# A change to a kernel

A Trainium2 kernel in Tile. Each change is traced through the code before it is run; then its result is given, and at the end why.

## The inputs

From the reference program:

~~~python
D_MODEL = 1024
BATCH = 1
SEQ = 1024
DEPTH = 2
MEM_LEN = 256
BRANCH_WIDTH = D_MODEL // 2
N_BRANCH = 3
DA_QK_DIM = 64
DA_V_DIM = 2 * DA_QK_DIM
DA_WIDTH = BRANCH_WIDTH
DA_HEADS = DA_WIDTH // DA_V_DIM
DA_QK_WIDTH = 2 * DA_HEADS * DA_QK_DIM
RW_HEAD = 64
RW_WIDTH = BRANCH_WIDTH
RW_HEADS = RW_WIDTH // RW_HEAD
RW_DECAY_LORA = 64
RW_AAA_LORA = 64
RW_SHIFT_WIDTH = 3 * RW_WIDTH + RW_DECAY_LORA + RW_AAA_LORA
MU_SPLITS = (RW_WIDTH, 2 * RW_WIDTH, 3 * RW_WIDTH, 3 * RW_WIDTH + RW_DECAY_LORA)
CA_HEADS = 4
CA_WIDTH = BRANCH_WIDTH
CA_HEAD_DIM = CA_WIDTH // CA_HEADS
ROPE_THETA = 500000.0
ROPE_FRAC = 4
Q_BLOCK = 128
NORM_EPS = 1e-6
GN_EPS = 64e-5
IN_SIZES = (
    DA_QK_WIDTH, DA_QK_WIDTH, DA_WIDTH, DA_WIDTH,
    RW_WIDTH, RW_WIDTH, RW_WIDTH, RW_DECAY_LORA, RW_AAA_LORA,
    RW_WIDTH,
    CA_WIDTH, CA_WIDTH,
    N_BRANCH * D_MODEL,
)
IN_WIDTH = sum(IN_SIZES)
IN_SPLITS = tuple(sum(IN_SIZES[:i + 1]) for i in range(len(IN_SIZES) - 1))
def setup_inputs(seed: int = 0) -> dict:
    key = jax.random.key(seed)
    ks = jax.random.split(key, 24)
    L = DEPTH
    n = lambda k, shape, s: s * jax.random.normal(k, shape, jnp.float32)
    return {
        'x': n(ks[0], (BATCH, SEQ, D_MODEL), 1.0),
        'mem': n(ks[1], (BATCH, MEM_LEN, D_MODEL), 1.0),
        'norm_g': 1.0 + n(ks[2], (L, D_MODEL), 0.05),
        'mem_norm_g': 1.0 + n(ks[3], (L, D_MODEL), 0.05),
        'w_in': n(ks[4], (L, D_MODEL, IN_WIDTH), D_MODEL ** -0.5),
        'w_mem_kv': n(ks[5], (L, D_MODEL, 2 * CA_WIDTH), D_MODEL ** -0.5),
        'da_q_norm': 1.0 + n(ks[6], (L, DA_QK_DIM), 0.05),
        'da_k_norm': 1.0 + n(ks[7], (L, DA_QK_DIM), 0.05),
        'da_lambda': n(ks[8], (L, 4, DA_QK_DIM), 0.1),
        'da_subln': 1.0 + n(ks[9], (L, DA_V_DIM), 0.05),
        'rw_mu': jax.random.uniform(ks[10], (L, RW_SHIFT_WIDTH), jnp.float32),
        'rw_w0': -3.0 + n(ks[11], (L, RW_WIDTH), 1.0),
        'rw_w_up': n(ks[12], (L, RW_DECAY_LORA, RW_WIDTH), 0.1),
        'rw_a0': n(ks[13], (L, RW_WIDTH), 0.1),
        'rw_a_up': n(ks[14], (L, RW_AAA_LORA, RW_WIDTH), RW_AAA_LORA ** -0.5),
        'rw_k_k': 0.85 + n(ks[15], (L, RW_WIDTH), 0.05),
        'rw_k_a': 1.0 + n(ks[16], (L, RW_WIDTH), 0.05),
        'rw_r_k': n(ks[17], (L, RW_HEADS, RW_HEAD), 0.1),
        'rw_ln_g': 1.0 + n(ks[18], (L, RW_WIDTH), 0.05),
        'rw_ln_b': n(ks[19], (L, RW_WIDTH), 0.02),
        'ca_q_norm': 1.0 + n(ks[20], (L, CA_HEAD_DIM), 0.05),
        'ca_k_norm': 1.0 + n(ks[21], (L, CA_HEAD_DIM), 0.05),
        'w_branch': n(ks[22], (L, N_BRANCH, BRANCH_WIDTH, D_MODEL), BRANCH_WIDTH ** -0.5),
        'w_out': n(ks[23], (L, D_MODEL, D_MODEL), D_MODEL ** -0.5),
    }
def setup_inputs(seed=0):
    import zlib
    import numpy as np
    out = dict(_drawn_inputs(seed))
    spreads = {}
    factors = {'mem_norm_g': 8.0,
     'da_q_norm': 3.146,
     'da_k_norm': 3.028,
     'da_lambda': 3.619,
     'da_subln': 3.262,
     'rw_a0': 3.156,
     'rw_k_k': 3.698,
     'rw_ln_b': 6.058,
     'ca_q_norm': 8.0,
     'ca_k_norm': 8.0}
    for name, (base, spread) in spreads.items():
        noise = np.random.default_rng([zlib.crc32(name.encode()), seed]).standard_normal(out[name].shape)
        drawn = base * np.exp(spread * noise) if base else spread * noise
        out[name] = __import__('jax').numpy.asarray(drawn.astype(out[name].dtype))
    for name, factor in factors.items():
        out[name] = (out[name] * factor).astype(out[name].dtype)
    return out
~~~

## The kernel

This version passes the check below. Parts that the changes do not touch are left out, as marked.

~~~python
import math
from contextlib import ExitStack
from itertools import islice
import numpy as np
import concourse.bass as bass
import concourse.tile as tile
from concourse import mybir
from concourse._compat import with_exitstack
F32 = mybir.dt.float32
F32R = mybir.dt.float32r
BF16 = mybir.dt.bfloat16
I32 = mybir.dt.int32
AF = mybir.ActivationFunctionType
ALU = mybir.AluOpType
AX = mybir.AxisListType
P = 128
S = 1024
D = 1024
DEPTH = 2
NK = D // P
M = 256
NT = S // P
C = 64
EPS = 1e-6
# ... lines 25 to 27 left out
T_DAQ, T_DAK, T_DAV, T_DAZ = 0, 4, 8, 12
# ... lines 29 to 31 left out
_sizes = dict(g=8, mg=8, mu=13, w0=4, a0=4, kk=4, ka=4, rk=4, lg=4, lb=4,
              caq=1, cak=1, daq=1, dak=1, sub=1)
PC, _o = {}, 0
for _k, _n in _sizes.items():
    PC[_k] = (_o, _o + _n)
    _o += _n
NPAR = _o
_csizes = dict(ident=128, bones=128, mask=128)
CC, _o = {}, 0
for _k, _n in _csizes.items():
    CC[_k] = (_o, _o + _n)
    _o += _n
NCON = _o
# ... lines 45 to 51 stand in the diff
def constants():
    c = np.zeros((P, NCON), np.float32)
    def part(name):
        return c[:, CC[name][0]:CC[name][1]]
    part("ident")[:] = np.eye(P)
    blk = np.arange(P) // 64
    part("bones")[:] = blk[:, None] == blk[None, :]
    att = np.zeros((P, 2 * S + P), np.float32)
    s = np.arange(64)[:, None]
    t = np.arange(64)[None, :]
    m = np.concatenate([s <= t, s < t], axis=1)
    part("mask")[:] = np.concatenate([m, m], axis=0)
    att[:, 2 * S:] = np.where(np.arange(P)[:, None] >= np.arange(P)[None, :], 0.0, NEG)
    inv = (np.float32(1.0) / (np.float32(500000.0) ** (np.arange(0, 16, 2, dtype=np.float32) / np.float32(16)))).astype(np.float32)
    ang = (np.arange(S, dtype=np.float32)[None, :] * inv[:, None]).astype(np.float32).astype(np.float64)
    att[:, :S] = 1.0
    for b in (0, 8, 64, 72):
        att[b:b + 8, :S] = np.cos(ang)
        att[b:b + 8, S:2 * S] = np.sin(ang) if b % 64 else -np.sin(ang)
    return c, att
def layout(inp):
# ... lines 73 to 79 left out
    def twice(a):
        return np.concatenate([a, a], axis=1)[:, :, None]
    lam = np.broadcast_to(f["da_lambda"].reshape(L, 1, 256), (L, P, 256))
    par = np.concatenate([
# ... lines 84 to 86 left out
        twice(f["da_q_norm"]), twice(f["da_k_norm"]), f["da_subln"][:, :, None]], axis=2)
# ... lines 88 to 103 left out
def trunk(ctx, tc, io, out, layers=DEPTH, dump=None):
    nc = tc.nc
    PSUM, DRAM = bass.MemoryType.PSUM, bass.MemoryType.DRAM
    cp = ctx.enter_context(tc.tile_pool(name="cp", bufs=1))
    lp = ctx.enter_context(tc.tile_pool(name="lp", bufs=1))
    hp = ctx.enter_context(tc.tile_pool(name="hp", bufs=1))
    wp = ctx.enter_context(tc.tile_pool(name="wp", bufs=2))
    tp = ctx.enter_context(tc.tile_pool(name="tp", bufs=2))
    dp = ctx.enter_context(tc.tile_pool(name="dp", bufs=1, space=DRAM))
    pj = ctx.enter_context(tc.tile_pool(name="pj", bufs=2, space=PSUM))
    pa = ctx.enter_context(tc.tile_pool(name="pa", bufs=2, space=PSUM))
    pu = ctx.enter_context(tc.tile_pool(name="pu", bufs=1, space=PSUM))
    pg = ctx.enter_context(tc.tile_pool(name="pg", bufs=3, space=PSUM))
# ... lines 117 to 135 left out
    def ttv(o, a, b, op, eng=None):
        (eng or nc.vector).tensor_tensor(o, a, b, op=op)
    def stt(o, a, s, b, op0, op1):
        nc.vector.scalar_tensor_tensor(o, a, s, b, op0=op0, op1=op1)
# ... lines 140 to 142 left out
    def rsqrt(o, ms, n, scale, eps, post=1.0, tag="rs"):
        v = tp.tile([P, 16], F32, name="rs_v", tag=tag + "_v")[:, :n]
        t = tp.tile([P, 16], F32, name="rs_t", tag=tag + "_t")[:, :n]
        i = tp.tile([P, 16], I32, name="rs_i", tag=tag + "_i")[:, :n]
        nc.vector.tensor_scalar(v, ms, scale, eps, op0=ALU.mult, op1=ALU.add)
        nc.vector.tensor_scalar(i, v.bitcast(I32), 1, None, op0=ALU.arith_shift_right)
        nc.vector.tensor_scalar(i, i, -1, 0x5F3759DF, op0=ALU.mult, op1=ALU.add)
        y = i.bitcast(F32)
        for k in range(3):
            ttv(t, y, y, ALU.mult)
            stt(t, t, -0.5, v, ALU.mult, ALU.mult)
            if k < 2:
                stt(y, t, 1.5, y, ALU.add, ALU.mult)
            else:
                stt(o, t, 1.5, y, ALU.add, ALU.mult)
        if post != 1.0:
            nc.vector.tensor_scalar(o, o, post, None, op0=ALU.mult)
    def weight(src, eng=None, wp=wp):
        raw = wp.tile([P, 8 * P], F32, name="w_raw", tag="w_raw", bufs=2)
# ... lines 162 to 174 left out
    def half(h):
        return slice(h * 512, h * 512 + 512)
    def project(h, l, j, take, eng=None):
        w = weight(io["w_in"][l, j], eng)
        for hf in range(2):
            ps = pj.tile([P, 512], F32, name="ps_pj", tag="pj")
            product(ps, w, h, NK, slice(0, P), half(hf))
            taken(take, hf, ps)
    later = []
    def taken(take, hf, ps):
        old = later[:]
# ... lines 186 to 189 left out
        for n, then in old:
# ... lines 191 to 195 left out
    def put_off(then, n=1):
        later.append((n, then))
    def in_steps(gen, n=2):
        def then():
            if next(gen, then) is not then:
                put_off(then, n)
        put_off(then)
    def run_later():
        while later:
            later.pop(0)[1]()
    def transpose(o, i):
        nc.tensor.transpose(o, i, ident)
    def token_sums(ps, sq, n, rhs, first=True, last=True):
# ... lines 209 to 212 left out
    def token_sums3(mp, ss, sq, rhs, bufs=2, eng=None):
# ... lines 214 to 217 left out
        def sums(first, ss=ss):
# ... lines 219 to 233 left out
    def pcol(l, name, i=0):
        return par[:, l, PC[name][0] + i:PC[name][0] + i + 1]
    y_d = dp.tile([3, 4, P, S], F32, name="y_d")
    z_d = dp.tile([3, 4, P, S], F32, name="z_d")
# ... lines 238 to 261 left out
        m = lp.tile([P, 13 + 8 + 8 + 4 + 8 + 8], F32, name="misc", tag="misc")
# ... lines 263 to 281 left out
        nc.vector.tensor_scalar(q["sub"], pc("sub"), 1.0 - lam_init, None, op0=ALU.mult)
# ... lines 283 to 288 left out
        nc.vector.tensor_reduce(e2, pr, axis=AX.X, op=ALU.add)
# ... lines 290 to 299 left out
    def memory_norm(kb, mp, mt):
# ... lines 301 to 307 left out
        ss = pg.tile([P, 512], F32, name="ps_ss", tag="g")
# ... lines 309 to 322 left out
    def memory_store(mp, l, kv, r2, gqk):
        for jj in range(2):
            sq = mp.tile([P, 512], F32, name="sq", bufs=2)
            nc.scalar.activation(sq, kv[:, jj * 2:jj * 2 + 2, :].rearrange("p j m -> p (j m)"), AF.Square)
            if jj == 0:
                first = sq
        yield
        ss = pg.tile([P, 512], F32, name="ps_ss", tag="g")
# ... lines 331 to 334 left out
        ttv(rv, ss[:, :8].rearrange("p (j t) -> p j t", t=2), r2[:, 2:4].unsqueeze(1).to_broadcast([P, 4, 2]), ALU.mult)
        rsqrt(r, r, 8, 1.0 / P, EPS)
        ttv(rv, rv, r2[:, 0:2].unsqueeze(1).to_broadcast([P, 4, 2]), ALU.mult)
        yield
        for jj in range(2):
            rb = pg.tile([P, 512], F32, name="ps_rb", tag="g")
            spread(rb, r[:, jj * 4:jj * 4 + 4], 4, 1)
            js = slice(jj * 2, jj * 2 + 2)
            stt(kv[:, js, :].rearrange("p j m -> p (j m)"), kv[:, js, :].rearrange("p j m -> p (j m)"),
                gqk[:, l:l + 1], rb, ALU.mult, ALU.mult)
            yield
        for j in range(4, 8, 2):
            pt = pg.tile([P, 512], F32, name="ps_t", tag="g")
            for t in range(4):
                transpose(pt[:, t * P:(t + 1) * P], kv[:, j + t // 2, (t % 2) * P:(t % 2) * P + P])
            kvt = kv[:, j:j + 2, :].rearrange("p j (t d) -> p j t d", t=2)
            for t in range(2):
                nc.scalar.activation(kvt[:, :, t, :], pt.rearrange("p (j t d) -> p j t d", j=2, t=2)[:, :, t, :], AF.Copy,
                                     scale=r2[:, t:t + 1])
        for j in (0, 4):
            nc.gpsimd.dma_start(kv_d[l, j:j + 4].rearrange("j p m -> p j m"), kv[:, j:j + 4, :])
    def take_silu(n, i):
        def take(hf, ps):
            th = tp.tile([P, 512], F32, name="z_t", tag="tb", bufs=TB)
            nc.scalar.activation(th, ps, AF.Tanh, scale=0.5)
            stt(th, th, 1.0, ps, ALU.add, ALU.mult)
            nc.gpsimd.dma_start(z_d[n, i][:, half(hf)], th)
        return take
    def take_gate(n, d):
        def take(hf, ps):
            tg = tp.tile([P, 512], F32, name="z_t", tag="tb", bufs=TB)
            nc.scalar.activation(tg, ps, AF.Tanh, scale=0.5)
            nc.gpsimd.dma_start(g_d[n, d][:, half(hf)], tg)
        return take
# ... lines 369 to 374 stand in the diff
        def steps(self, h, l):
            ahead = None
            for t, (j, take) in enumerate(self.items):
                w = ahead or weight(io["w_in"][l, j])
                ahead = weight(io["w_in"][l, self.items[t + 1][0]]) if t + 1 < len(self.items) else None
                for hf in range(2):
                    ps = pj.tile([P, 512], F32, name="ps_pj", tag="pj")
                    n = 0
                    for k in range(NK):
                        for a, b in ((0, 0), (0, 1), (1, 0)):
                            nc.tensor.matmul(ps, w[a][:, k, :], h[b][:, k, half(hf)],
                                             start=n == 0, stop=n == 3 * NK - 1)
                            n += 1
# ... lines 388 to 394 stand in the diff
                    next(self.gen)
        def until(self, n):
            while self.done < n:
                next(self.gen)
    def shifted(l, q, mp, mi, hf, ps, carry, o):
        m = mp.tile([P, 513], F32, name="sh_m", bufs=2)
        if hf == 0:
            nc.gpsimd.memset(m[:, 0:1], 0.0)
        else:
            nc.scalar.copy(m[:, 0:1], carry)
        nc.scalar.activation(m[:, 1:513], ps, AF.Identity, scale=pcol(l, "mu", mi))
        if hf == 0:
            nc.scalar.copy(carry, m[:, 512:513])
        stt(o, ps, q["omu"][:, mi:mi + 1], m[:, 0:512], ALU.mult, ALU.add)
    def lora_inputs(l, q, h, ch, mp):
        lw = [ch.tile([P, S], F32R, name=f"lw{i}") for i in range(2)]
        carry = mp.tile([P, 1], F32, name="carry", bufs=4)
        def take(hf, ps):
# ... lines 413 to 415 left out
            for i in range(2):
                a, b = (slice(0, 64), slice(64, 128))[::1 - 2 * i]
                nc.scalar.activation(lw[i][a, half(hf)], raw[a], AF.Copy)
                ttv(lw[i][b, half(hf)], raw[a], lw[i][a, half(hf)].bitcast(F32), ALU.subtract)
        project(h, l, T_LORA, take)
        return lw
    def lora_weights(l, mp):
# ... lines 423 to 426 left out
        for i in range(2):
            a, b = (slice(0, 64), slice(64, 128))[::1 - 2 * i]
            nc.scalar.activation(hi[i][a], raw[a], AF.Copy)
            nc.scalar.activation(hi[i][b], raw[a], AF.Copy)
# ... lines 431 to 433 left out
    def rwkv_project(l, q, h, mp, lora, lw, dc, p):
# ... lines 435 to 437 left out
        def tile(hf, n, shape=(P, 512), bufs=2):
            T[hf][n] = mp.tile(list(shape), F32, name="o_" + n, bufs=bufs)
            return T[hf][n]
# ... lines 441 to 469 left out
        def take_k(hf, ps):
# ... lines 471 to 477 left out
            def then():
                sums(hf == 0)
                rn = mp.tile([P, 8], F32, name="rn", bufs=2)
                nc.vector.tensor_scalar(rn, ss[:, hf * 8:hf * 8 + 8], 2.0, 2e-24, op0=ALU.mult, op1=ALU.max)
                nc.vector.reciprocal(rn, rn)
                b = tp.tile([P, 512], F32, name="spread", tag="ta", bufs=TA)
                nc.scalar.copy(b.rearrange("p (j f) -> p j f", f=C), rn.unsqueeze(2).to_broadcast([P, 8, C]))
                def then2():
                    rb = pg.tile([P, 512], F32, name="ps_rb", tag="g")
                    for j in range(4):
                        transpose(rb[:, j * P:(j + 1) * P], b[:, j * P:(j + 1) * P])
                    di, dd = t["dn"][:, :, 1:65], t["dd"]
                    ra, kb = tile(hf, "ra", (P, 8, P)), tile(hf, "kb", (P, 8, P), 1)
                    stt(ra[:, :, 64:128], c3(k), q["nkk"][:, p:p + 1], dd[:, :, 0:64], ALU.mult, ALU.mult)
                    stt(k, k, pcol(l, "kk", p), rb, ALU.mult, ALU.mult)
                    stt(k, t["ta"], 1.0, k, ALU.add, ALU.mult)
                    ttv(kb[:, :, 0:64], c3(t["kf"]), di, ALU.mult, nc.gpsimd)
                    ttv(kb[:, :, 64:128], c3(k), di, ALU.mult)
                    store(kb_d, kb.rearrange("p c t -> p (c t)"), hf)
                put_off(then2)
# ... lines 498 to 502 left out
        def take_r(hf, ps):
# ... lines 504 to 509 left out
            def then():
                pb = pg.tile([P, 512], F32, name="ps_bo", tag="g")
                nc.tensor.matmul(pb, bones, r, start=True, stop=True)
                ttv(t["v"], pb, t["v"], ALU.mult)
                store(bv_d, t["v"], hf)
            put_off(then)
        carry = {n: mp.tile([P, 1], F32, name="carry_" + n, bufs=2) for n in "kvr"}
        for hf in range(2):
            decay(hf)
        ss = pu.tile([P, 512], F32, name="ps_ss", tag="u")
        for t, take in ((T_RWK, take_k), (T_RWV, take_v), (T_RWR, take_r)):
            project(h, l, t + p, take)
    def rwkv_run(l, ch, dc, sts, fill):
# ... lines 523 to 531 left out
        def scores(x):
            x["sc"] = ch.tile([P, 4, 4, 2, P], F32, name="sc")
            for pr, hd, hc, _ in heads:
                ps = pg.tile([P, 512], F32, name="ps_sc", tag="g")
                for c in range(4):
                    nc.tensor.matmul(ps[:, c * P:(c + 1) * P], x["kb"][hc, pr, c, :], x["ra"][hc, pr, c, :],
                                     start=True, stop=True)
                ttv(x["sc"][:, pr, :, hd, :], ps.rearrange("p (n t) -> p n t", t=P),
                    mask.unsqueeze(1).to_broadcast([P, 4, P]), ALU.mult)
# ... lines 541 to 611 left out
        def chunk(x, a, c, n, yn):
# ... lines 613 to 622 left out
            if n < 15:
                d = pu.tile([P, 512], F32, name="ps_e", tag="u")
                for pr, hd, hc, cols in heads:
                    nc.tensor.matmul(d[hc, pr * 64:pr * 64 + 64], kn[:, pr, c, hc], vu[:, pr, c, hc], start=pr == 0, stop=True,
                                     skip_group_check=True)
# ... lines 628 to 638 left out
            for pr, hd, hc, cols in heads:
                nc.tensor.matmul(a[0:64, cols], sc[:, pr, c, hd, 0:64], vu[:, pr, c, hc], start=False, stop=True,
                                 skip_group_check=True)
# ... lines 642 to 654 left out
        def finish(yn, qt):
            for du in range(2):
                both = slice(du * 2, du * 2 + 2)
                zs = ch.tile([P, 2, 256], F32, name="rzs", bufs=2)
                bv = ch.tile([P, 2, 256], F32, name="rbv", bufs=2)
                nc.sync.dma_start(zs, z_d[1, both][:, :, qt * 256:qt * 256 + 256].rearrange("e p t -> p e t"))
                nc.sync.dma_start(bv, bv_d[qt][:, both])
                ps = pg.tile([P, 512], F32, name="ps_y", tag="g")
                for j in range(4):
                    p = du * 2 + j // 2
                    transpose(ps[:, j * P:(j + 1) * P], yn[:, j % 2, p * P:p * P + P])
                y = ch.tile([P, 2, 256], F32, name="ry", bufs=2)
                for e in range(2):
                    nc.scalar.activation(y[:, e, :], ps[:, e * 256:e * 256 + 256], AF.Identity,
                                         scale=pcol(l, "lg", du * 2 + e), bias=pcol(l, "lb", du * 2 + e))
                ttv(y, y, bv, ALU.add)
                ttv(y, y, zs, ALU.mult, nc.gpsimd)
                nc.gpsimd.dma_start(y_d[1, both][:, :, qt * 256:qt * 256 + 256].rearrange("e p t -> p e t"), y)
        x = load(0)
        fill(F_0)
        old = None
        for qt in range(4):
            scores(x)
            by_tokens(x)
            ahead = load(qt + 1) if qt < 3 else None
# ... lines 680 to 695 left out
            old = (yn, qt)
# ... lines 697 to 700 left out
    def cross_queries(mp):
        x = dict(q=mp.tile([P, S], F32, name="cq", bufs=3), es=mp.tile([P, NT], F32, name="ces", bufs=3))
        def take(hf, ps):
# ... lines 704 to 707 left out
            def then():
                if hf == 0:
                    x["ss"] = pu.tile([P, 512], F32, name="ps_ss", tag="u")
                sums(hf == 0, x["ss"][:, hf * 4:])
                if hf == 1:
                    rsqrt(x["es"], x["ss"][:, :NT], NT, 1.0 / P, EPS, post=P ** -0.5)
            put_off(then)
        return x, take
    def cross_run(mp, kT, vm, i, x, fill):
        zs = mp.tile([P, S], F32, name="zs", bufs=1)
        nc.sync.dma_start(zs, z_d[2, i])
        pT = [mp.tile([P, S], F32, name="dwT", bufs=2) for _ in range(2)]
        def scores(t2):
            ps = pg.tile([P, 512], F32, name="ps_c", tag="g")
            for u in range(2):
                t = t2 * 2 + u
                nc.tensor.matmul(ps[:, u * M:u * M + M], x["q"][:, t * P:t * P + P], kT[:, i, :], start=True, stop=True)
            mx = mp.tile([P, 2], F32, name="cmx", bufs=2)
            ls = mp.tile([P, 2], F32, name="cls", bufs=2)
            pv = ps.rearrange("p (u m) -> p u m", u=2)
            nc.vector.tensor_reduce(mx, pv, axis=AX.X, op=ALU.max)
            stt(mx, mx, -1.0, x["es"][:, t2 * 2:t2 * 2 + 2], ALU.mult, ALU.mult)
            e = mp.tile([P, 2, M], F32, name="ce", bufs=3)
            for u in range(2):
                t = t2 * 2 + u
                nc.scalar.activation(e[:, u, :], pv[:, u, :], AF.Exp, scale=x["es"][:, t:t + 1], bias=mx[:, u:u + 1],
                                     accum_out=ls[:, u:u + 1])
            nc.vector.reciprocal(ls, ls)
            for u in range(2):
                nc.vector.tensor_scalar(e[:, u, :], e[:, u, :], ls[:, u:u + 1], None, op0=ALU.mult)
            return e
        def turn(t2, e):
            pt = pa.tile([P, 512], F32, name="ps_t", tag="a")
            for u in range(2):
                for m in range(2):
                    transpose(pt[:, (m * 2 + u) * P:(m * 2 + u + 1) * P], e[:, u, m * P:m * P + P])
            for m in range(2):
                nc.vector.tensor_copy(pT[m][:, t2 * 256:t2 * 256 + 256], pt[:, m * 256:m * 256 + 256])
        ee = []
        for t2 in range(4):
            ee.append(scores(t2))
            fill(C_S)
            if t2:
                turn(t2 - 1, ee[t2 - 1])
                fill(C_T)
        fill(C_E)
        turn(3, ee[3])
        fill(C_E)
        for hf in range(2):
            ps = pg.tile([P, 512], F32, name="ps_o", tag="g")
            for m in range(2):
                nc.tensor.matmul(ps, vm[:, i, m, :], pT[m][:, half(hf)], start=m == 0, stop=m == 1)
# ... lines 760 to 784 stand in the diff
                rsqrt(r, ss[0][:, :16], 16, 1.0 / 64, EPS)
                bs = [spread_by_tokens(r[:, hf * 8:hf * 8 + 8], 4, 2) for hf in range(2)]
                def then():
                    for hf in range(2):
                        rb = pa.tile([P, 512], F32, name="ps_rb", tag="a")
                        for j in range(4):
# ... lines 791 to 800 stand in the diff
                    if hf == 0:
                        ss.append(pu.tile([P, 512], F32, name="ps_ss", tag="u"))
# ... lines 803 to 914 stand in the diff
            if (n, d) in early:
                tg = []
                for hf in range(2):
                    tg.append(tp.tile([P, 512], F32, name="tg", tag="tb" if hf else "ta", bufs=TB if hf else TA))
                    nc.sync.dma_start(tg[hf], g_d[n, d][:, half(hf)])
                return lambda: tg
            return lambda: project_gate(n, d)
        def project_gate(n, d):
            wg = weight(io["w_in"][l, T_GATE + n * 8 + d])
            tg = []
            for hf in range(2):
                ps = pj.tile([P, 512], F32, name="ps_pj", tag="pj")
                product(ps, wg, h, NK, slice(0, P), half(hf))
                tg.append(tp.tile([P, 512], F32, name="tg", tag="tb" if hf else "ta", bufs=TB if hf else TA))
                nc.scalar.activation(tg[hf], ps, AF.Tanh, scale=0.5)
            return tg
        def branch(si):
            if si < len(steps):
                return weight(io["w_branch"][l, steps[si][1], steps[si][2] // 2], wp=mp)
        ahead = [gate(*steps[0])]
        wnext = branch(0)
        for si, (ni, n, d) in enumerate(steps):
            if d == 0:
# ... lines 938 to 944 stand in the diff
                wb, wnext = wnext, branch(si + 2)
            if si + 1 < len(steps):
                ahead.append(gate(*steps[si + 1]))
            for hf, tg in enumerate(ahead.pop(0)()):
                pb = pg.tile([P, 512], F32, name="ps_b", tag="g")
                k3 = 0
                for i in range(4):
                    for a, b in ((0, yh), (0, yl), (1, yh)):
                        nc.tensor.matmul(pb, wb[a][:, i, (d % 2) * P:(d % 2) * P + P], b[i][:, half(hf)],
                                         start=k3 == 0, stop=k3 == 11)
                        k3 += 1
                if ni == 0:
                    stt(mg[:, d, half(hf)], tg, 1.0, pb, ALU.add, ALU.mult)
                else:
                    stt(tg, tg, 1.0, pb, ALU.add, ALU.mult)
                    ttv(mg[:, d, half(hf)], mg[:, d, half(hf)], tg, ALU.add)
    def project_out(l, mp, mg, hnext):
        last = l == layers - 1
        hh, hl = hnext
        for hf in range(2):
            for k in range(NK):
                split(hh[:, k, half(hf)], hl[:, k, half(hf)], mg[:, k, half(hf)], nc.vector)
        for hf in range(2):
            x1 = mp.tile([P, NK, 512], F32, name="x1", bufs=2)
            ss = pg.tile([P, 512], F32, name="ps_ss", tag="g")
            for d in range(NK):
                w = weight(io["w_out"][l, d], nc.vector)
                xo = mp.tile([P, 512], F32, name="xo", bufs=3)
                nc.sync.dma_start(xo, (io["xT"] if l == 0 else x_d)[d][:, half(hf)])
                n = 2 if last and hf == 1 and d == NK - 1 else 1
                for i in range(n):
                    toks = slice(i * 512 // n, (i + 1) * 512 // n)
                    at = slice(hf * 512 + toks.start, hf * 512 + toks.stop)
                    ps = pj.tile([P, 512], F32, name="ps_pj", tag="pj")[:, toks]
                    product(ps, w, hnext, NK, slice(0, P), at)
                    stt(x1[:, d, toks], ps, 0.25, xo[:, toks], ALU.mult, ALU.add)
# ... lines 981 to 996 left out
    class Halves:
        def __init__(self):
            self.t = {}
        def add(self, hf):
            self.t[hf] = hp.tile([P, NK, 512], F32R, name=f"hl{hf}", tag=f"hl{hf}")
# ... lines 1002 to 1007 left out
        for hf in range(2):
# ... lines 1009 to 1011 left out
        for hf in range(2):
# ... lines 1013 to 1016 left out
    def begin(kb):
        xs = [hp.tile([P, NK, 512], F32, name="x_0", tag="hl1")]
# ... lines 1019 to 1021 left out
        with tc.tile_pool(name="mem", bufs=1) as mm, tc.tile_pool(name="x0", bufs=2) as mp:
            with tc.high_priority(), tc.manual_schedule(
                    engines={mybir.EngineType.PE, mybir.EngineType.DVE, mybir.EngineType.Activation}):
                xs.append(mp.tile([P, NK, 512], F32, name="x_1", bufs=1))
                tiles = [(l, j) for l in range(layers) for j in range(8)]
                raws, ws, pss = {}, {}, {}
                def load(s):
                    raws[s] = wp.tile([P, 8 * P], F32, name="w_raw", tag="w_raw", bufs=2) if s % 3 < 2 else                         mp.tile([P, 8 * P], F32, name="m_raw", bufs=1)
# ... lines 1030 to 1044 left out
                def tile_product(s):
                    l, j = tiles[s]
                    w = [t.rearrange("p (k c) -> p k c", k=NK) for t in ws[s]]
                    pss[s] = (pg.tile([P, 512], F32, name="ps_m", tag="g") if s % 2 else
# ... lines 1049 to 1138 left out
                todo[14].append(lambda: rwz.append(weight(io["w_in"][0, T_RWZ], nc.vector)))
# ... lines 1140 to 1144 left out
                rwz.append(weight(io["w_in"][0, T_RWZ + 1], nc.vector))
# ... lines 1146 to 1150 left out
    kb = tc.tile_pool(name="kvb", bufs=1, side="right")
    kvb = kb.__enter__()
    h, store = begin(kvb)
    for l in range(layers):
# ... lines 1155 to 1157 left out
        def gate():
            g = queue.pop(0)
            early.add(g)
            return T_GATE + g[0] * 8 + g[1], take_gate(*g)
        dense = Dense(h, l)
        units = {}
        def lazy(*name):
            return lambda hf, ps: units[name](hf, ps)
        silus = [(T_CAZ + i, take_silu(2, i)) for i in range(4)] + [(T_DAZ + i, take_silu(0, i)) for i in range(4)]
        for i in range(EARLY):
            dense.add(*gate())
            if i % 3 == 0 and i:
                for _ in range(min(2, len(silus))):
                    dense.add(*silus.pop(0))
        assert not silus
        n_ca = []
        for i in range(4):
# ... lines 1175 to 1180 stand in the diff
                nc.gpsimd.memset(st, 0.0)
            dc = sp.tile([P, 4, 16], F32, name="dc")
            with tc.tile_pool(name="rwj", bufs=2) as mp:
                if l:
                    first_silus(h, [weight(io["w_in"][l, T_RWZ + p]) for p in range(2)])
                else:
                    in_steps(step for i in range(layers) for step in store(i))
                lora = lora_weights(l, mp)
                lw = lora_inputs(l, q, h, mp, mp)
                project(h, l, T_RWZ + 2, take_silu(1, 2))
                for p in range(4):
                    rwkv_project(l, q, h, mp, lora, lw, dc, p)
                project(h, l, T_RWZ + 3, take_silu(1, 3))
                run_later()
                if l == 0:
                    kb.__exit__(None, None, None)
            with tc.tile_pool(name="ch", bufs=1) as ch, tc.manual_schedule(engines={mybir.EngineType.PE}):
                dense.limit = n_ca[0] - 1
                rwkv_run(l, ch, dc, sts, dense.fill)
                dense.until(n_ca[0] - 1)
        with tc.tile_pool(name="kvp", bufs=1) as kp, tc.tile_pool(name="cap", bufs=2) as mp, \
                tc.manual_schedule(engines={mybir.EngineType.PE}):
# ... lines 1203 to 1207 left out
            for i in range(2):
                x, units["c", i] = cross_queries(mp)
                us.append(x)
                dense.until(n_ca[i])
            for i in range(4):
                if i < 2:
                    x, units["c", i + 2] = cross_queries(mp)
                    us.append(x)
                dense.limit = n_ca[i + 2]
# ... lines 1217 to 1223 stand in the diff
            nc.sync.dma_start(neg, io["att"][:, 2 * S:])
            identb = mp.tile([P, P], BF16, name="identb", bufs=1)
# ... lines 1226 to 1253 stand in the diff
                merge(l, h, mp, mg, early)
            if dump is not None and l == layers - 1:
                dump(nc, y_d=y_d, z_d=z_d, mg=mg)
            hn = new_h()
            with tc.tile_pool(name="oup", bufs=1) as mp:
                project_out(l, mp, mg, hn)
            h = hn
def kernel(**inputs):
    import concourse.bacc as _bacc
    from concourse.bass_utils import run_bass_kernel_spmd as _run
    nc = _bacc.Bacc("TRN2", target_bir_lowering=False, num_devices=1)
    arrays, io = {}, {}
    for name, a in layout(inputs).items():
        arrays[f"in_{name}_dram"] = a
        io[name] = nc.dram_tensor(f"in_{name}_dram", a.shape, F32, kind="ExternalInput").ap()
    out = nc.dram_tensor("out_0_dram", (NK, P, S), F32, kind="ExternalOutput").ap()
# ... lines 1270 to 1272 left out
    return np.ascontiguousarray(r.results[0]["out_0_dram"].reshape(D, S).T)[None]
~~~

## The check

Each version is built for the chip and then run in the instruction-level simulator with its race detector on. The run must end, and the outputs must be finite and agree with the reference within bounds. A version can fail by a data race, a semaphore race, a deadlock, NaN or inf, wrong values, a read of memory that it has not written, or a refusal by the build. The simulator fills memory that was never written with NaN and refuses most reads of bytes that still belong to an earlier tile. Tile gives a tile its slot at its first write; tiles of one tag take their slots in the order in which the code first writes them, while other ready work may be reordered; a deadlock over slots is found when the kernel is built. The race detector takes semaphore waits and drains, with what follows from them, as order. Queue order serves between TensorE's matmuls and transposes, except in the row-tile case below; on another engine it does not order a compute instruction's write after an earlier compute instruction's read, whatever the distance. It also counts as data races, when nothing orders them, two engines on one PSUM bank and 32-partition quadrant, reads included; two matmuls from different row tiles of one tiling mode into one bank and quadrant; and two Pool instructions in which different Q7 cores both read or both write the same 16 partitions, the cores being counted from each operand's start partition. A wait on an engine's compute instruction covers its earlier compute instructions. Most reads of SBUF or PSUM bytes last written under another tensor's name are refused, padding included.

## Change 1, to the kernel above

~~~diff
--- before.py
+++ after.py
@@ -45,7 +45,8 @@
 F_0, F_INV, F_H, F_U, F_S, F_END = 40, 147, (18, 8), 7, 6, 60
 EARLY = 15
 C_S, C_T, C_E = 7, 3, 6
-FD = (0, 1, 1, 1)
+D_A, D_B, D_C, D_T = (4, 5, 5, 6, 6, 6, 7, 7), (0, 0, 0, 0, 6, 6, 6, 6), (11, 11, 11, 10, 4, 4, 4, 4), (14, 8)
+L_SUM, L_RB, L_ROPE, L_V = 16, 20, 24, 8
 STEPS = [(n, d) for n in (1, 2, 0) for d in range(NK)]
 TA, TB = 2, 2
 ORDER = [s for s in STEPS[::2] + STEPS[1::2] if s[1]]
@@ -369,6 +370,7 @@
     class Dense:
         def __init__(self, h, l):
             self.items, self.done, self.limit, self.gen = [], 0, 0, self.steps(h, l)
+            self.n, self.due = 0, []
         def add(self, j, take):
             self.items.append((j, take))
             return len(self.items)
@@ -388,7 +390,16 @@
                             if n == 3 * NK:
                                 taken(take, hf, ps)
                                 self.done = t + hf
+                            self.n += 1
+                            while self.due and self.due[0][0] <= self.n:
+                                self.due.pop(0)[1]()
                             yield
+        def after(self, n, then):
+            self.due.append((self.n + n, then))
+            self.due.sort(key=lambda d: d[0])
+        def flush(self):
+            while self.due:
+                self.due.pop(0)[1]()
         def fill(self, n):
             for _ in range(n):
                 if self.done < self.limit:
@@ -760,25 +771,35 @@
             y = mp.tile([P, 512], F32, name="cy", bufs=2)
             ttv(y, ps, zs[:, half(hf)], ALU.mult)
             nc.gpsimd.dma_start(y_d[2, i][:, half(hf)], y)
-    def diff_prepare(l, q, mp, rope):
+    def diff_prepare(l, q, mp, rope, after):
         cos, sin, rot = rope
-        x = dict(es=mp.tile([P, NT, 2], F32, name="des", bufs=2), k=mp.tile([P, S], F32, name="dk", bufs=1),
-                 q=mp.tile([P, S], F32, name="dq", bufs=1), v=mp.tile([P, NT, P], F32, name="dv", bufs=2))
+        x = {}
+        shapes = dict(es=([P, NT, 2], 2), k=([P, S], 1), q=([P, S], 1), v=([P, NT, P], 3))
+        def tile(n):
+            if n not in x:
+                x[n] = mp.tile(shapes[n][0], F32, name="d" + n, bufs=shapes[n][1])
+            return x[n]
         def rotate(n):
             g = x[n]
             for c in (0, 64):
-                nc.sync.dma_start(rot[n][c:c + 8, :], g[c + 8:c + 16, :])
-                nc.sync.dma_start(rot[n][c + 8:c + 16, :], g[c:c + 8, :])
+                nc.sync.dma_start(rot[c:c + 8, :], g[c + 8:c + 16, :])
+                nc.sync.dma_start(rot[c + 8:c + 16, :], g[c:c + 8, :])
+            sns = []
             for hf in range(2):
-                sn = mp.tile([P, 512], F32, name="dsn", bufs=2)
-                ttv(sn, rot[n][:, half(hf)], sin[:, half(hf)], ALU.mult, nc.gpsimd)
-                ttv(g[:, half(hf)], g[:, half(hf)], cos[:, half(hf)], ALU.mult)
-                ttv(g[:, half(hf)], g[:, half(hf)], sn, ALU.add)
+                sns.append(mp.tile([P, 512], F32, name="dsn", bufs=2))
+                ttv(sns[hf], rot[:, half(hf)], sin[:, half(hf)], ALU.mult, nc.gpsimd)
+            def then():
+                for hf in range(2):
+                    ttv(g[:, half(hf)], g[:, half(hf)], cos[:, half(hf)], ALU.mult)
+                for hf in range(2):
+                    ttv(g[:, half(hf)], g[:, half(hf)], sns[hf], ALU.add)
+            after(L_ROPE, then)
         def taker(n):
-            g, ss = x[n], []
+            ss = []
             def rest():
+                g = x[n]
                 if n == "q":
-                    rsqrt(x["es"].rearrange("p t c -> p (t c)"), ss[0][:, :16], 16, 1.0 / 64, EPS, post=0.125)
+                    rsqrt(tile("es").rearrange("p t c -> p (t c)"), ss[0][:, :16], 16, 1.0 / 64, EPS, post=0.125)
                     rotate(n)
                     return
                 r = mp.tile([P, 16], F32, name="dkr", bufs=2)
@@ -791,10 +812,10 @@
                             transpose(rb[:, j * P:(j + 1) * P], bs[hf][:, j * P:(j + 1) * P])
                         ttv(g[:, half(hf)], g[:, half(hf)], rb, ALU.mult)
                     rotate(n)
-                put_off(then)
+                after(L_RB, then)
             def take(hf, ps):
                 sq = mp.tile([P, 512], F32, name="sq", bufs=2)
-                nc.scalar.activation(g[:, half(hf)], ps, AF.Identity, scale=pcol(l, "da" + n))
+                nc.scalar.activation(tile(n)[:, half(hf)], ps, AF.Identity, scale=pcol(l, "da" + n))
                 nc.scalar.activation(sq, ps, AF.Square)
                 sums = token_sums3(mp, None, sq, hindb)
                 def then():
@@ -803,112 +824,143 @@
                     sums(hf == 0, ss[0][:, hf * 8:])
                     if hf == 1:
                         rest()
-                put_off(then)
+                after(L_SUM, then)
             return take
         def take_v(hf, ps):
-            vt = mp.tile([P, 512], F32, name="dsn", bufs=2)
+            vt = mp.tile([P, 512], F32, name="dvt", bufs=1)
             nc.scalar.copy(vt, ps)
             def then():
                 pt = pa.tile([P, 512], F32, name="ps_t", tag="a")
                 for j in range(4):
                     transpose(pt[:, j * P:j * P + P], vt[:, j * P:j * P + P])
-                nc.scalar.copy(x["v"][:, hf * 4:hf * 4 + 4, :].rearrange("p t d -> p (t d)"), pt)
-            put_off(then)
+                nc.scalar.copy(tile("v")[:, hf * 4:hf * 4 + 4, :].rearrange("p t d -> p (t d)"), pt)
+            after(L_V, then)
         return x, dict(k=taker("k"), q=taker("q"), v=take_v)
-    def diff_run(l, q, te, mp, identb, negb, kl, i, x, beside):
-        qk, v, es = x, x["v"], x["es"]
-        zs = te.tile([P, S], F32, name="zs", bufs=1)
-        nc.sync.dma_start(zs, z_d[0, i])
+    def diff_split(mp, kl, x):
         qs = [mp.tile([P, S], F32R, name="dqs", bufs=2) for _ in range(2)]
         kh = [mp.tile([P, S], F32R, name="dkh", bufs=2) for _ in range(2)]
+        x["s"] = qs, kh
         rows = (slice(0, 64), slice(64, 128))
         for hf in range(2):
             hs = half(hf)
             for c in range(2):
+                a = rows[c]
+                nc.scalar.activation(qs[c][a, hs], x["q"][a, hs], AF.Copy)
+                nc.scalar.activation(kh[c][a, hs], x["k"][a, hs], AF.Copy)
+            for c in range(2):
                 a, b = rows[c], rows[1 - c]
-                nc.scalar.activation(qs[c][a, hs], qk["q"][a, hs], AF.Copy)
-                ttv(qs[c][b, hs], qk["q"][a, hs], qs[c][a, hs].bitcast(F32), ALU.subtract)
-                nc.scalar.activation(kh[c][a, hs], qk["k"][a, hs], AF.Copy)
-                nc.scalar.activation(kh[c][b, hs], qk["k"][a, hs], AF.Copy)
-                ttv(kl[c][a, hs], qk["k"][a, hs], kh[c][a, hs].bitcast(F32), ALU.subtract)
-        ov = te.tile([P, NT, P], F32, name="dov", bufs=1)
-        oss = te.tile([P, NT], F32, name="doss", bufs=2)
-        def scores(t):
+                ttv(qs[c][b, hs], x["q"][a, hs], qs[c][a, hs].bitcast(F32), ALU.subtract)
+                ttv(kl[c][a, hs], x["k"][a, hs], kh[c][a, hs].bitcast(F32), ALU.subtract)
+                nc.scalar.activation(kh[c][b, hs], x["k"][a, hs], AF.Copy)
+            yield
+    def diff_run(l, q, te, mp, identb, negb, kl, i, x, fill, tail, ahead):
+        (qs, kh), v, es = x["s"], x["v"], x["es"]
+        own = {}
+        def scores(t, c, ps1, upto):
             nk = (t + 1) * P
-            nb = 1 if nk <= 512 else 2
-            ee, ll = [], []
-            for c in range(2):
-                mx = mp.tile([P, 2], F32, name="dmx", bufs=4)
-                ls = mp.tile([P, 2], F32, name="dls", bufs=4)
-                pss = []
-                for b in range(nb):
-                    n = min(512, nk - b * 512)
-                    ps = pg.tile([P, 512], F32, name="ps_d", tag="g")
-                    last = b == nb - 1
-                    tok, key = slice(t * P, t * P + P), slice(b * 512, b * 512 + n)
-                    nc.tensor.matmul(ps[:, :n], qs[c][:, tok], kh[c][:, key], start=True, stop=False,
-                                     skip_group_check=True)
-                    nc.tensor.matmul(ps[:, :n], qs[c][:, tok], kl[c][:, key], start=False, stop=not last,
-                                     skip_group_check=True)
-                    if last:
-                        nc.tensor.matmul(ps[:, n - P:n], identb, negb, start=False, stop=True, skip_group_check=True)
-                    nc.vector.tensor_reduce(mx[:, b:b + 1], ps[:, :n], axis=AX.X, op=ALU.max)
-                    pss.append((ps, n))
-                if nb == 2:
-                    ttv(mx[:, 0:1], mx[:, 0:1], mx[:, 1:2], ALU.max)
-                stt(mx[:, 0:1], mx[:, 0:1], -1.0, es[:, t, c:c + 1], ALU.mult, ALU.mult)
-                e = mp.tile([P, S], F32, name="de", bufs=4)
-                for b, (ps, n) in enumerate(pss):
-                    nc.scalar.activation(e[:, b * 512:b * 512 + n], ps[:, :n], AF.Exp, scale=es[:, t, c:c + 1],
-                                         bias=mx[:, 0:1], accum_out=ls[:, b:b + 1])
-                if nb == 2:
+            for b in range(len(ps1), upto):
+                n = min(512, nk - b * 512)
+                ps = pg.tile([P, 512], F32, name="ps_d", tag="g")
+                last = (b + 1) * 512 >= nk
+                tok, key = slice(t * P, t * P + P), slice(b * 512, b * 512 + n)
+                nc.tensor.matmul(ps[:, :n], qs[c][:, tok], kh[c][:, key], start=True, stop=False, skip_group_check=True)
+                nc.tensor.matmul(ps[:, :n], qs[c][:, tok], kl[c][:, key], start=False, stop=not last,
+                                 skip_group_check=True)
+                if last:
+                    nc.tensor.matmul(ps[:, n - P:n], identb, negb, start=False, stop=True, skip_group_check=True)
+                if b == 0:
+                    own["mx", c] = mp.tile([P, 2], F32, name="dmx", bufs=4)
+                nc.vector.tensor_reduce(own["mx", c][:, b:b + 1], ps[:, :n], axis=AX.X, op=ALU.max)
+                ps1.append((ps, n))
+        def exps(t, c, pss):
+            mx, ls = own["mx", c], mp.tile([P, 2], F32, name="dls", bufs=4)
+            if len(pss) == 2:
+                ttv(mx[:, 0:1], mx[:, 0:1], mx[:, 1:2], ALU.max)
+            stt(mx[:, 0:1], mx[:, 0:1], -1.0, es[:, t, c:c + 1], ALU.mult, ALU.mult)
+            e = mp.tile([P, S], F32, name="de", bufs=4)
+            for b, (ps, n) in enumerate(pss):
+                nc.scalar.activation(e[:, b * 512:b * 512 + n], ps[:, :n], AF.Exp, scale=es[:, t, c:c + 1],
+                                     bias=mx[:, 0:1], accum_out=ls[:, b:b + 1])
+            return e, ls
+        def combine(t, ee, ll):
+            nk = (t + 1) * P
+            for ls in ll:
+                if nk > 512:
                     ttv(ls[:, 0:1], ls[:, 0:1], ls[:, 1:2], ALU.add)
-                ee.append(e)
-                ll.append(ls)
-            return ee, ll
-        def finish(t, ee, ll):
-            nk = (t + 1) * P
-            nb = 1 if nk <= 512 else 2
             cf = mp.tile([P, 2], F32, name="dcf", bufs=2)
             nc.vector.reciprocal(cf[:, 0:1], ll[0][:, 0:1])
             nc.vector.reciprocal(cf[:, 1:2], ll[1][:, 0:1])
             stt(cf[:, 1:2], cf[:, 1:2], ll[0][:, 0:1], q["nlam"], ALU.mult, ALU.mult)
             stt(ee[0][:, :nk], ee[1][:, :nk], cf[:, 1:2], ee[0][:, :nk], ALU.mult, ALU.add)
+            return t, ee[0], cf
+        def turn(t, e, cf):
             wT = mp.tile([P, NT, P], F32, name="dwT", bufs=2)
-            for b in range(nb):
+            for b in range(t // 4 + 1):
                 n = min(4, t + 1 - b * 4)
                 pt = pa.tile([P, 512], F32, name="ps_t", tag="a")
                 for j in range(n):
-                    transpose(pt[:, j * P:j * P + P], ee[0][:, (b * 4 + j) * P:(b * 4 + j + 1) * P])
+                    transpose(pt[:, j * P:j * P + P], e[:, (b * 4 + j) * P:(b * 4 + j + 1) * P])
                 dst = wT[:, b * 4:b * 4 + n, :].rearrange("p t k -> p (t k)")
-                if t % 2 == 0:
+                if b == 0:
                     nc.scalar.copy(dst, pt[:, :n * P])
                 else:
                     nc.vector.tensor_copy(dst, pt[:, :n * P])
+            return t, wT, cf
+        def values(t, wT, cf):
+            if t == 0:
+                own["ov"] = te.tile([P, NT, P], F32, name="dov", bufs=1)
+                own["oss"] = te.tile([P, NT], F32, name="doss", bufs=2)
+            ov, oss = own["ov"], own["oss"]
             po = pa.tile([P, 512], F32, name="ps_o", tag="a")
             for j in range(t + 1):
                 nc.tensor.matmul(po[:, :P], wT[:, j, :], v[:, j, :], start=j == 0, stop=j == t)
             nc.scalar.activation(ov[:, t, :], po[:, :P], AF.Identity, scale=cf[:, 0:1])
             jk = mp.tile([P, P], F32, name="djk", bufs=2)
             nc.scalar.activation(jk, ov[:, t, :], AF.Square, accum_out=oss[:, t:t + 1])
-        pend = []
+        old = None
         for t in range(NT):
-            pend.append((t, *scores(t)))
-            if t:
-                finish(*pend.pop(0))
-            if t == 2:
-                run_later()
-        finish(*pend.pop(0))
-        beside()
+            nb = t // 4 + 1
+            com = combine(*old) if old else None
+            p0, p1 = [], []
+            scores(t, 0, p0, nb)
+            e0, l0 = exps(t, 0, p0)
+            fill(D_A[t])
+            scores(t, 1, p1, 1)
+            if nb == 1:
+                e1, l1 = exps(t, 1, p1)
+            tur = turn(*com) if com else None
+            fill(D_B[t])
+            if nb == 2:
+                scores(t, 1, p1, 2)
+                e1, l1 = exps(t, 1, p1)
+            fill(D_C[t])
+            if t == 0 and tail:
+                tail()
+            if tur:
+                values(*tur)
+            old = t, (e0, e1), (l0, l1)
+        com = combine(*old)
+        splits = ahead()
+        next(splits, None)
+        fill(D_T[0])
+        tur = turn(*com)
+        fill(D_T[1])
+        values(*tur)
+        ov, oss = own["ov"], own["oss"]
         rsqrt(oss, oss, NT, 1.0 / P, EPS, tag="ds")
         ttv(ov, ov, oss.unsqueeze(2).to_broadcast([P, NT, P]), ALU.mult)
-        for hf in range(2):
-            pt = pa.tile([P, 512], F32, name="ps_t", tag="a")
-            for j in range(4):
-                transpose(pt[:, j * P:j * P + P], ov[:, hf * 4 + j, :])
-            y = te.tile([P, 512], F32, name="dy", bufs=2)
-            stt(y, pt, q["sub"], zs[:, half(hf)], ALU.mult, ALU.mult)
-            nc.gpsimd.dma_start(y_d[0, i][:, half(hf)], y)
+        next(splits, None)
+        def turning():
+            zs = te.tile([P, S], F32, name="zs", bufs=1)
+            nc.sync.dma_start(zs, z_d[0, i])
+            for hf in range(2):
+                pt = pa.tile([P, 512], F32, name="ps_t", tag="a")
+                for j in range(4):
+                    transpose(pt[:, j * P:j * P + P], ov[:, hf * 4 + j, :])
+                y = te.tile([P, 512], F32, name="dy", bufs=1)
+                stt(y, pt, q["sub"], zs[:, half(hf)], ALU.mult, ALU.mult)
+                nc.gpsimd.dma_start(y_d[0, i][:, half(hf)], y)
+        return turning
     def merge(l, h, mp, mg, early):
         steps = [(ni, n, d) for ni, n in enumerate((1, 2, 0)) for d in range(NK)]
         def gate(ni, n, d):
@@ -938,7 +990,7 @@
                 yh = [mp.tile([P, S], F32R, name="yh", bufs=4) for _ in range(4)]
                 yl = [mp.tile([P, S], F32R, name="yl", bufs=4) for _ in range(4)]
                 for i in range(4):
-                    yr = mp.tile([P, S], F32, name="yr", bufs=2)
+                    yr = mp.tile([P, S], F32, name="yr", bufs=4)
                     nc.sync.dma_start(yr, y_d[n, i])
                     split(yh[i], yl[i], yr, nc.vector)
             if d % 2 == 0:
@@ -1175,6 +1227,12 @@
             n_ca.append(dense.add(T_CAQ + i, lazy("c", i)))
         for i in range(2):
             n_ca.append(dense.add(*gate()))
+        n_da = {}
+        for n, i in [("v", 0), ("k", 0), ("q", 0), ("v", 1)] + [(n, i + (n == "v")) for i in range(1, 4) for n in "kqv"]:
+            if i < 4:
+                n_da[n, i] = dense.add({"v": T_DAV, "k": T_DAK, "q": T_DAQ}[n] + i, lazy(n, i))
+        for i in range(4):
+            n_all = dense.add(*gate())
         with tc.tile_pool(name="st", bufs=1) as sp:
             sts = [(sp.tile([P, 4, P], F32, name=f"st{i}"), sp.tile([P, 4, 64], F32, name=f"sk{i}")) for i in range(2)]
             for st, _ in sts:
@@ -1217,7 +1275,8 @@
                 cross_run(mp, kT, vm, i, us[i], dense.fill)
                 dense.until(n_ca[i + 2])
             run_later()
-        with tc.tile_pool(name="dte", bufs=1) as te, tc.tile_pool(name="atp", bufs=2) as mp:
+        with tc.tile_pool(name="dte", bufs=1) as te, tc.tile_pool(name="atp", bufs=2) as mp, tc.manual_schedule(
+                engines={mybir.EngineType.PE, mybir.EngineType.DVE, mybir.EngineType.Activation}):
             att = mp.tile([P, 2 * S], F32, name="att", bufs=1)
             nc.sync.dma_start(att, io["att"][:, :2 * S])
             neg = tp.tile([P, 512], F32, name="neg", tag="ta", bufs=TA)[:, :P]
@@ -1226,28 +1285,39 @@
             negb = mp.tile([P, P], BF16, name="negb", bufs=1)
             nc.scalar.copy(identb, ident)
             nc.scalar.copy(negb, neg)
-            rot = {n: mp.tile([P, S], F32, name="rot_" + n, bufs=1) for n in "kq"}
-            for n in "kq":
-                nc.gpsimd.memset(rot[n], 0.0)
+            rot = mp.tile([P, S], F32, name="rot", bufs=1)
+            nc.gpsimd.memset(rot, 0.0)
             rope = (att[:, :S], att[:, S:], rot)
             kl = [mp.tile([P, S], F32R, name=f"dkl{c}", bufs=1) for c in range(2)]
             for c, b in enumerate((slice(64, 128), slice(0, 64))):
                 nc.gpsimd.memset(kl[c][b, :].bitcast(F32), 0.0)
-            def prepare_head(i):
-                x, takes = diff_prepare(l, q, mp, rope)
-                for n, tl in (("v", T_DAV), ("k", T_DAK), ("q", T_DAQ)):
-                    project(h, l, tl + i, takes[n])
-                return x
-            def gates(n):
-                for _ in range(n):
-                    project(h, l, *gate())
-            unit = prepare_head(0)
-            gates(1)
-            run_later()
+            xs = []
             for i in range(4):
-                ahead = prepare_head(i + 1) if i < 3 else None
-                diff_run(l, q, te, mp, identb, negb, kl, i, unit, lambda: gates(FD[i]))
-                unit = ahead
+                x, takes = diff_prepare(l, q, mp, rope, dense.after)
+                xs.append(x)
+                for n in takes:
+                    units[n, i] = takes[n]
+            def ahead(i):
+                def splits():
+                    if i < 4:
+                        dense.until(n_da["q", i])
+                        dense.flush()
+                        yield from diff_split(mp, kl, xs[i])
+                return splits
+            dense.limit = n_all
+            dense.until(n_da["q", 0])
+            dense.fill(48)
+            first = ahead(0)()
+            next(first)
+            dense.fill(16)
+            next(first)
+            tail = None
+            for i in range(4):
+                fill = dense.fill if i < 3 else lambda n: dense.fill(int(n * 0.8))
+                tail = diff_run(l, q, te, mp, identb, negb, kl, i, xs[i], fill, tail, ahead(i + 1))
+            dense.until(n_all)
+            dense.flush()
+            tail()
         with tc.tile_pool(name="mgp", bufs=1) as mp1:
             mg = mp1.tile([P, NK, S], F32, name="mg")
             with tc.tile_pool(name="mep", bufs=1) as mp:
~~~

### Trace

1. The diff, hunk by hunk.
- Constants: `FD` goes; `D_A`, `D_B`, `D_C`, `D_T` and the `L_*` delays come.
- `Dense`: a matmul counter `self.n`, a list `due`, and `after` and `flush`.
- `diff_prepare`: tiles are made lazily. Tags are `des` 2, `dk` 1, `dq` 1, `dv` 3. One `rot` serves both k and q, and callbacks go through `after`.
- `take_v`: tag `dvt`, one slot.
- `diff_split`: a generator, one half per yield, writing `dqs`, `dkh` and `kl`.
- `diff_run`: split into scores, exps, combine, turn and values, with `fill` calls between; it returns `turning`.
- `merge`: `yr` goes from 2 to 4 slots.
- Dense list: v0 k0 q0 v1, k1 q1 v2, k2 q2 v3, k3 q3, then four gates.
- Attention section: `manual_schedule` over PE, DVE and Activation, then the driver loop.

2. What is one `fill` step? In `steps` the `yield` stands at the level of `n += 1`, inside the loops over `k` and `(a, b)`. One step is therefore one matmul: 8*3 = 24 per half and 48 per item. `taken(take, hf, ps)` fires on the 24th matmul of a half, and `self.done = t + hf` equals the value `add` returned after the second half. No callback printed advances the generator.

3. Does the section start exactly at v0? The cross loop ends with `dense.until(n_ca[5])`, with limit `n_ca[5]`, and `fill` stops at `done < limit`. So dense stands at the end of the second gate, before v0. `until(n_da["q", 0])` then runs v0, k0 and q0. Call that point position 0. From there:
- v1 takes 1-48, k1 49-96, q1 97-144.
- v2 takes 145-192, k2 193-240, q2 241-288.
- v3 takes 289-336, k3 337-384, q3 385-432.
The first-half takes of k1, k2 and k3 fire at 72, 216 and 360.

4. Start of the driver. `dense.fill(48)` brings the position to 48. `next(first)` flushes the due callbacks and splits half 0 of head 0. `dense.fill(16)` gives 64, and `next(first)` splits half 1. The one-slot `dk` is next written at 72, after every read of k0. Head 0 closes, eight steps clear.

5. Steps per call of `diff_run`:
- `D_A`: 4+5+5+6+6+6+7+7 = 46.
- `D_B`: 24.
- `D_C`: 11+11+11+10+16 = 59.
- Together 129 before `splits = ahead()`, then `D_T` 14 and 8 between the two `next(splits, None)` calls. The total is 151, against 144 for a head's three items, so dense drifts 7 steps further each time.

6. Head 1's split, in run 0. The run starts at 64. At `ahead()` the position is 193, q1 is already done (144), and `flush` runs what is due. Half 0 is split at 193. The fills give 207 and 215, and half 1 is split at 215. The take of k2 is at 216, so k1's reads are all issued first, by one step. This head closes.

7. Head 2's split, in run 1. The run starts at 215. `until(n_da["q", 2])` needs 288, and the position is 344, so it adds nothing. Half 0 is split at 344. `fill(D_T[0])` gives 358. `fill(D_T[1])` runs 359 to 366, and its second step, 360, is the 24th matmul of k3's first half. There `take` runs `nc.scalar.activation(tile(n)[:, half(hf)], ps, AF.Identity, ...)`, with `tile("k")` making head 3's `dk`. Only after `values` and `rsqrt` does `next(splits, None)` emit half 1 of head 2, whose lines are `nc.scalar.activation(kh[c][a, hs], x["k"][a, hs], AF.Copy)` and `ttv(kl[c][a, hs], x["k"][a, hs], ...)`.

8. Can the slot serve both? `k=([P, S], 1)` gives one slot for tag `dk`. Head 3's tile takes it at its first write, the activation of step 360. That needs head 2's tile released, which needs all its accessors, among them the later half-1 reads. The activations among those reads stand behind the activation of step 360 on Activation's own queue. The section is under `manual_schedule` with Activation named, so they keep code order. The write waits for reads queued behind it on the same engine. This is a slot cycle, not a stale read, since Tile withholds the slot instead of overwriting it.

9. Could a limit stop the dense steps earlier? `dense.limit = n_all` covers all the items and four gates, and only run 3 scales its fills by 0.8. Run 1 uses the bare `dense.fill`. Nothing printed moves the count.

10. Other tags.
- `dv`, three slots: v3's first half is copied at about 320, in run 1. v0's last read is `values` at the end of run 0, before 215 is left behind. It holds.
- `des`, two slots: es2 is written at about 304, after run 0's last `exps`. It holds.
- `dvt`, one slot: the half taken at 24 is transposed at 31, before the take at 48. It holds.
- `dq`: q3's take at 408 falls after head 2's split at 366. It holds.
- `dqs` and `dkh`: the new tiles are first written after all eight trips of scores. They hold.

11. Is PSUM another cycle? With `nb == 2`, component 0 takes two `pg` banks and `exps` reads them before component 1's second bank is asked for; component 1's first bank is the third. Three slots suffice for these tiles. The bodies of `token_sums3` and `spread_by_tokens` are left out and nothing is inferred from them.

12. `rot` and `neg`. `rot` is wholly zeroed by `memset`, then its rows are rewritten by DMA, and Pool reads it through tracked dependencies. Rows 16-63 stay zero, and `sin` is zero there too. Bytes are defined. `yr` adds two 4 KiB slots per partition; the pool total cannot be formed from the printed lines.

13. Weighing. Heads 0 and 1 clear the one-slot `dk`, the second by a single step, and head 2 misses by six: the k3 write at 360 comes before the split at 366. The order is fixed by the code on a manually scheduled engine, so the cycle does not depend on timing, and slot cycles are found when the kernel is built, ahead of any race or value check. The forecast is a deadlock over the `dk` slot.

Verdict before the run: it deadlocks (chance of passing: 6 in 100).

### Result

The version deadlocked.

~~~text
DeadlockException: Deadlock detected!
Tile misc_12478 (needed by I-12479, InstTensorScalarPtr from kernel.py::272) is waiting for a slot of tag 'misc' (without tag= or offset=, a tile's tag is its name) of pool 'lp' (bufs=1); all of that tag's slots are held by misc_1033.
Tile zs_10021 (needed by I-10022, InstDMACopy from kernel.py::955) is waiting for a slot of tag 'zs' (without tag= or offset=, a tile's tag is its name) of pool 'dte' (bufs=1); all of that tag's slots are held by zs_9257.
Tile w_raw_9828 (needed by I-9831, InstDMACopy from kernel.py::165) is waiting for a slot of tag 'w_raw' (without tag= or offset=, a tile's tag is its name) of pool 'wp' (bufs=2); all of that tag's slots are held by w_raw_9299, w_raw_9549.
Tile dk_9158 (needed by I-9159, InstActivation from kernel.py::818) is waiting for a slot of tag 'dk' (without tag= or offset=, a tile's tag is its name) of pool 'atp' (bufs=1); all of that tag's slots are held by dk_8420.
If the tiles on a line above must be live at the same time, raise bufs= for their tag or give some of them another tag.
  line 1340, in kernel: with tile.TileContext(nc) as tc:
~~~

## Trying a fix

Step 7 found this fault. `dk_9158`, first written by I-9159 at line 818, is head 3's key tile; `dk_8420` is head 2's, whose second split comes six steps too late. The `zs`, `w_raw` and `misc` lines follow. `D_T` must give up seven steps, which adds no memory.

~~~diff
--- before.py
+++ after.py
@@ -46,5 +46,5 @@
 EARLY = 15
 C_S, C_T, C_E = 7, 3, 6
-D_A, D_B, D_C, D_T = (4, 5, 5, 6, 6, 6, 7, 7), (0, 0, 0, 0, 6, 6, 6, 6), (11, 11, 11, 10, 4, 4, 4, 4), (14, 8)
+D_A, D_B, D_C, D_T = (4, 5, 5, 6, 6, 6, 7, 7), (0, 0, 0, 0, 6, 6, 6, 6), (11, 11, 11, 10, 4, 4, 4, 4), (9, 6)
 L_SUM, L_RB, L_ROPE, L_V = 16, 20, 24, 8
 STEPS = [(n, d) for n in (1, 2, 0) for d in range(NK)]
~~~

Each run now takes 129 + 15 = 144 steps, so the second splits stand at 208 and 352, eight steps before the key takes at 216 and 360. The q callbacks end at 183, 327 and 471, before the first splits at 193, 337 and 481. No space is added. A second fault in the left-out helpers, in the larger `yr` or in the later heads may have been hidden, but the printed tags show none. Chance of passing: 77 in 100.

The patched version passed the check.

The run confirms that the slot cycle is gone and nothing behind it fails; the patched version was not run on a chip. The patch cures the fault and keeps the single slot. It gives up seven dense steps of overlap between a full run's splits. "`D_T` must give up seven steps" overstates: by the count four would do, with the split at 358. "Each run now takes 129 + 15 = 144 steps" holds for runs 0 to 2; run 3 scales its fills by 0.8, and no later split waits on it. A second slot for `k` is another place, its space untested.

## Why change 1 failed

Tile gives a slot at the first write, once the old tile's accessors have released it, and `manual_schedule` holds the named engines to code order. On such an engine a first write may not stand ahead of the last reads, on that same engine, of the tile whose slot it needs.

Before the change `dk` also had one slot, and `prepare_head(i + 1)` already stood ahead of `diff_run`. That section had no `manual_schedule`, so the ready reads could be ordered ahead of the blocked write.

On a chip. The build stops while the instructions are being ordered, so no program exists and nothing reaches a chip.

The trace in hindsight. The forecast was right, and for the real cause. Steps 5, 7 and 8 decided it, and they hold. Head 1's margin of one step in step 6 also recounts. The patched version shows that the other slot tags (`dv`, `des`, `dvt`, `dq`, `dqs`, `dkh`) and the PSUM doubt of step 11, with its left-out helpers, hold under its schedule; so do the undefined-byte question of `rot` and the space for `yr` in step 12. The trace named no second fault, and the run showed none.

To carry over. When a generator's work is interleaved by step counts in a manually scheduled section, count for every head, with the drift per run, the step that first writes a tile whose tag has no free slot and the step that emits the last read of the tile whose slot it needs. A head that clears by one step warns that the next may miss.
